# A change to a kernel

A Trainium2 kernel in raw Bass for eight cores. Each change is traced through the code before it is run; then its result is given, and at the end why.

## The inputs

From the reference program:

~~~python
D_MODEL = 1024
BATCH = 4
SEQ = 4096
DEPTH = 1
CTX_LEN = 256
GRID_W = 64
HG_HEADS = 8
HG_HEAD_DIM = 128
HG_WIDTH = HG_HEADS * HG_HEAD_DIM
CONV_WIDTH = 1024
CONV_K = 3
MIX_WIDTH = HG_WIDTH + CONV_WIDTH
HG_COLS = 5 * HG_WIDTH
CONV_COLS = 4 * CONV_WIDTH
IN_COLS = HG_COLS + CONV_COLS
CHUNK = 64
EPS = 1e-6
def setup_inputs(seed: int = 0) -> dict:
    key = jax.random.key(seed)
    ks = jax.random.split(key, 13)
    f32 = jnp.float32
    x = jax.random.normal(ks[0], (BATCH, SEQ, D_MODEL), f32)
    c = jax.random.normal(ks[1], (BATCH, D_MODEL), f32)
    ctx = jax.random.normal(ks[2], (BATCH, CTX_LEN, D_MODEL), f32)
    c_ctx = jax.random.normal(ks[3], (D_MODEL,), f32)
    norm_w = 1.0 + 0.02 * jax.random.normal(ks[4], (DEPTH, D_MODEL), f32)
    w_ada = 0.5 * D_MODEL ** -0.5 * jax.random.normal(ks[5], (DEPTH, D_MODEL, 3 * D_MODEL), f32)
    b_ada = 0.02 * jax.random.normal(ks[6], (DEPTH, 3 * D_MODEL), f32)
    w_in = D_MODEL ** -0.5 * jax.random.normal(ks[7], (DEPTH, D_MODEL, IN_COLS), f32)
    hg_lb_logits = 0.1 * jax.random.normal(ks[8], (2, DEPTH + 1, HG_WIDTH), f32)
    hg_onorm_w = 1.0 + 0.02 * jax.random.normal(ks[9], (DEPTH, HG_HEAD_DIM), f32)
    conv_w = CONV_K ** -0.5 * jax.random.normal(ks[10], (DEPTH, CONV_K, CONV_WIDTH), f32)
    w_out = MIX_WIDTH ** -0.5 * jax.random.normal(ks[11], (DEPTH, MIX_WIDTH, D_MODEL), f32)
    final_norm_w = 1.0 + 0.02 * jax.random.normal(ks[12], (D_MODEL,), f32)
    return {'x': x, 'c': c, 'ctx': ctx, 'c_ctx': c_ctx, 'norm_w': norm_w, 'w_ada': w_ada,
            'b_ada': b_ada, 'w_in': w_in, 'hg_lb_logits': hg_lb_logits, 'hg_onorm_w': hg_onorm_w,
            'conv_w': conv_w, 'w_out': w_out, 'final_norm_w': final_norm_w}
~~~

## The kernel

This version passes the check below. Parts that the changes do not touch are left out, as marked.

~~~python
import numpy as np
from contextlib import ExitStack
import concourse.bass as bass
import concourse.mybir as mybir
from concourse.bass_utils import run_bass_kernel_spmd
F32 = mybir.dt.float32
BF16 = mybir.dt.bfloat16
AF = mybir.ActivationFunctionType
ALU = mybir.AluOpType
EPS = 1e-6
class Cfg:
    def __init__(self, D=1024, NH=8, NCC=8, T_OWN=2048, T_PRE=2048, T_CTX=256, GRID_W=64):
        self.D, self.NH, self.NCC = D, NH, NCC
# ... lines 14 to 19 left out
def build(cfg):
    D, NH, NCC, KD, NM = cfg.D, cfg.NH, cfg.NCC, cfg.KD, cfg.NM
    T_OWN, T_PRE, T_CTX = cfg.T_OWN, cfg.T_PRE, cfg.T_CTX
    HALF, NHALF = cfg.HALF, cfg.NHALF
    NBO, NBP = T_OWN // 512, T_PRE // 512
    NCO, NCP, NCX = T_OWN // 128, T_PRE // 128, T_CTX // 128
# ... lines 26 to 40 left out
    wout_d = dt("w_out", [128, NM * D])
    fw_d = dt("fw_bc", [128, D])
    out_d = dt("out", [T_OWN, D], "ExternalOutput")
    pe, act, dve, pool, sp = nc.tensor, nc.scalar, nc.vector, nc.gpsimd, nc.sync
    with ExitStack() as es:
        names = """d_lbl d_misc d_fw d_c d_wada0 d_wada1 d_gb d_x0 d_x1 d_x2 d_x3 d_x4 d_x5 d_x6 d_x7
            d_wp0 d_wp1 d_wh0 d_wh1 d_wc0 d_wc1 d_wo0 d_wo1 d_wo2 d_wo3 d_xr0 d_xr1 d_xr2 d_out0 d_out1 d_out2
            g_const g_ones g_lf v_lb a_lb a_c v_c p_ada v_mod v_gate a_sq0 a_ln a_rstd v_xs p_xT a_ev v_ev
            p_z a_sg p_v v_v a_lf v_sc v_e1 a_e1 a_eb v_kh p_kT v_kt p_P v_S
# ... lines 50 to 62 stand in the diff
        modsb = sb(es, "modsb", [128, 2 * KD, 2]); gvec = sb(es, "gvec", [128, KD, 2])
        lbl = sb(es, "lbl", [128, 2, 2, NH]); lbd = sb(es, "lbd", [128, 2, NH])
        oml = sb(es, "oml", [128, 2, NH]); noml = sb(es, "noml", [128, 2, NH])
        onw = sb(es, "onw", [128, 1]); convw = sb(es, "convw", [128, 3, NCC])
        normw = sb(es, "normw", [128, KD]); badafm = sb(es, "badafm", [128, 2 * KD])
        ones_b = sb(es, "ones_b", [128, 128], BF16)
        pb = [es.enter_context(nc.psum_tensor(f"pb{i}", [128, 512], F32)) for i in range(8)]
# ... lines 70 to 84 left out
        for (xd, hT, TT, which, tbase) in segs:
# ... lines 86 to 95 left out
        def consts_pool(e):
            n = 0
            def step(inst):
                return inst.then_inc(S["g_const"], 1)
            step(e.memset(ident_f[:], 0.0))
            e.wait_ge(S["g_const"], 1)
            step(e.affine_select(out=ident_f[:], in_=ident_f[:], pattern=[[-1, 128]], compare_op=ALU.not_equal,
                                 fill=1.0, base=0, channel_multiplier=1))
            e.wait_ge(S["g_const"], 2)
            step(e.tensor_copy(out=ident_b[:], in_=ident_f[:]))
            step(e.memset(maskA, 1.0))
            step(e.memset(maskB, 1.0))
            step(e.memset(scanmask[:], 1.0))
            step(e.memset(ones_b[:], 1.0))
            e.wait_ge(S["g_const"], 7)
            step(e.affine_select(out=maskA, in_=maskA, pattern=[[1, 128]], compare_op=ALU.is_ge,
# ... lines 112 to 118 stand in the diff
            e.dma_start(out=convw[:].rearrange("p a b -> p (a b)"), in_=convw_d[:, :]).then_inc(S["d_misc"], 16)
            e.dma_start(out=normw[:], in_=normw_d[:, :]).then_inc(S["d_misc"], 16)
            e.dma_start(out=badafm[:], in_=badafm_d[:, :]).then_inc(S["d_misc"], 16)
# ... lines 122 to 132 left out
        def stageA_pe(e):
            e.wait_ge(S["v_c"], 2)
            for kind in range(2):
                e.wait_ge(S[f"d_wada{kind}"], 16)
                for jo in range(KD):
                    col = (kind * KD + jo) * 2
                    for ji in range(KD):
                        mm = e.matmul(pb[6][:, col:col + 2], lhsT=wada_sb[kind][:, ji, jo * 128:(jo + 1) * 128],
                                      rhs=sc2[:, ji, :], start=(ji == 0), stop=(ji == KD - 1))
                mm.then_inc(S["p_ada"], 1)
            e.wait_ge(S["d_wada0"], 32)
            for hf in range(NHALF):
                for ji in range(KD):
                    mm = e.matmul(pb[4 + hf][:, 0:HALF], lhsT=screp[:, ji, :], rhs=wada_sb[0][:, ji, hf * HALF:(hf + 1) * HALF],
                                  start=(ji == 0), stop=(ji == KD - 1))
                mm.then_inc(S["p_ada"], 1)
# ... lines 149 to 159 left out
        def stageA_act(e):
# ... lines 161 to 165 left out
            for gi, (xd, hT, which, xi0, t0, G) in enumerate(xgroups):
# ... lines 167 to 175 left out
                for j in range(0, KD, 2):
                    e.wait_ge(S["p_xT"], gi * KD + j + 1)
                    e.activation(out=hT_slice(hT, j, t0, G), in_=pb[0][:, 0:G * 128], func=AF.Identity,
                                 scale=gvec[:, j, which:which + 1], bias=modsb[:, j, which:which + 1]).then_inc(S["a_ev"], 1)
# ... lines 180 to 233 left out
        for hd in range(NH):
# ... lines 235 to 243 left out
        def stageB_pe(e):
            after_stageA(e)
            def state_part(gi, grp):
# ... lines 247 to 253 left out
                for bi, (hd, wg, hT, tok0, n, form, ld, si, vbuf, vt0, first, nv) in enumerate(grp):
# ... lines 255 to 260 left out
                    for i in range(nch):
                        mm = e.matmul(pb[5 + bi][:, 0:128], lhsT=ktokb[jj % 4][:, i, :], rhs=vbuf[:, vt0 + i, :],
                                      start=(i == 0), stop=(i == nch - 1))
                    mm.then_inc(S["p_P"], 1)
            for gi, grp in enumerate(all_groups):
                for bi, (hd, wg, hT, tok0, n, form, ld, si, vbuf, vt0, first, nv) in enumerate(grp):
# ... lines 267 to 271 left out
                    for j in range(KD):
                        mm = e.matmul(pb[jj % 4][:, 0:n], lhsT=wp[hd % 2][:, wg, j, :], rhs=hT[:, j, tok0:tok0 + n],
                                      start=(j == 0), stop=(j == KD - 1))
                    mm.then_inc(S["p_z"], 1)
                    if nv is not None:
                        if hd * NVJ + nv > 0:
                            e.wait_ge(S["v_v"], hd * NVJ + nv)
                        for i in range(n // 128):
                            for j in range(KD):
                                mm = e.matmul(pb[4][:, i * 128:(i + 1) * 128], lhsT=hT[:, j, tok0 + i * 128:tok0 + (i + 1) * 128],
# ... lines 282 to 286 left out
        def stageB_act(e):
            after_stageA(e)
            for gi, grp in enumerate(all_groups):
# ... lines 290 to 295 left out
                for bi, (hd, wg, hT, tok0, n, form, ld, si, vbuf, vt0, first, nv) in enumerate(grp):
# ... lines 297 to 300 left out
                    e.activation(out=lft[jj % 4][:, 1:n + 1], in_=sgt[jj % 4][:, 0:n], func=AF.Ln,
                                 scale=noml[:, ld, hd:hd + 1], bias=1.0).then_inc(S["a_lf"], 1)
# ... lines 303 to 313 left out
        def stageB_dve(e):
# ... lines 315 to 334 left out
            for gi, grp in enumerate(all_groups):
# ... lines 336 to 344 left out
                for bi, (hd, wg, hT, tok0, n, form, ld, si, vbuf, vt0, first, nv) in enumerate(grp):
# ... lines 346 to 350 left out
                    if form == "suf":
                        e.tensor_tensor_scan(out=bb[:, 0:n], data0=ones512[:, 0:n], data1=lf[:, 1:n + 1], initial=0.0,
                                             op0=ALU.mult, op1=ALU.add).then_inc(S["v_sc"], 1)
# ... lines 354 to 358 left out
                    else:
                        e.wait_ge(S["g_lf"], hd + 1)
                        e.tensor_tensor_scan(out=bb[:, 0:n], data0=lf[:, 0:n], data1=ones512[:, 0:n], initial=0.0,
                                             op0=ALU.add, op1=ALU.mult).then_inc(S["v_sc"], 1)
                for bi, (hd, wg, hT, tok0, n, form, ld, si, vbuf, vt0, first, nv) in enumerate(grp):
# ... lines 364 to 367 left out
                    e.scalar_tensor_tensor(out=khat[jj % 4][:, 0:n], in0=sgt[jj % 4][:, 0:n], scalar=oml[:, ld, hd:hd + 1],
                                           in1=bbt[jj % 4][:, 0:n], op0=ALU.mult, op1=ALU.mult).then_inc(S["v_kh"], 1)
# ... lines 370 to 392 left out
        U1 = NH * NBO
        ymixT = sb(es, "ymixT", [128, NM, T_OWN], BF16)
        wh = [sb(es, f"wh{i}", [128, 5 * KD * 128], BF16) for i in range(2)]
        wc = [sb(es, f"wc{i}", [128, 4 * KD * 128], BF16) for i in range(2)]
# ... lines 397 to 410 stand in the diff
        vh = sb(es, "vh", [128, NCO, 128], BF16)
        SpF = sb(es, "SpF", [128, NCO, 128], BF16); SpG = sb(es, "SpG", [128, 4, 128], BF16)
# ... lines 413 to 425 stand in the diff
            return 3 - t % 4 if (t // 4) % 2 else t % 4
        def dF(hd):
            return 0 if hd % 2 else 1
# ... lines 429 to 433 left out
        for s in range(NS):
            n, m, t = s, s - 1, s - 4
            kinds = []
            if s < NE:
                P1, CV = n < U1, 0 <= m < U1
# ... lines 439 to 450 left out
        def bank_of(kind, i):
            return PRJ[ring_at[(kind, i)] % 4]
# ... lines 453 to 458 left out
        wog = [wh[0][:, 0:4 * D]] + [hT_own[:, b, :, :].rearrange("p j t -> p (j t)") for b in range(3)]
        wo4 = [w.rearrange("p (m d) -> p m d", m=4) for w in wog]
        hT3 = hT_own[:, 3, :, :].rearrange("p j t -> p (j t)")
# ... lines 462 to 468 stand in the diff
        tiles = [4 * blk2(U1 - 4 + j) + i for j in range(4) for i in range(4)]
        MORD = list(range(NH - 1)) + list(range(NH, NM)) + [NH - 1]
        def stageC_pe(e):
            after_stageB(e)
            def proj(kind, i, w, b):
                bank = take_bank(e, kind, i)
                for j in range(KD):
                    mm = e.matmul(bank[:, :], lhsT=w[:, j, :], rhs=hT_own[:, b, j, :], start=(j == 0), stop=(j == KD - 1))
                mm.then_inc(S["p_" + kind], 1)
            def keysT(s, n, t):
                if s > 1:
                    e.wait_ge(S["a_kt"], s - 1)
                if t >= 0:
                    e.wait_ge(S["v_k"], 2 * unit_of(t) + 2)
                    for x in range(4):
                        c = 4 * blk2(t) + x
                        tr = e.transpose(out=KT[:, x * 128:(x + 1) * 128], in_=kh[:, 1 - dF(t // 4), c * 128:(c + 1) * 128], identity=ident_b[:])
                if n < U1:
                    e.wait_ge(S["v_k"], 2 * n + 1)
                    for x in range(4):
# ... lines 489 to 512 stand in the diff
                if 2 * t + p > 0:
                    e.wait_ge(S["v_m"], 2 * t + p)
                for x in range(2):
                    c = 4 * blk2(t) + 2 * p + x
                    for d in range(2):
                        mm = e.matmul(AT[:, (2 * x + d) * 128:(2 * x + d + 1) * 128], lhsT=kh[:, d, c * 128:(c + 1) * 128],
                                      rhs=qh[:, d, c * 128:(c + 1) * 128], start=True, stop=True)
                mm.then_inc(S["p_AT"], 1)
            def heads_out(t):
                hd, dG = t // 4, 1 - dF(t // 4)
                e.wait_ge(S["v_m"], 2 * t + 2)
                e.wait_ge(S["g_SF"], 4 * (unit_of(t) + 1))
                if t > 0:
                    e.wait_ge(S["v_fin"], t)
                for k, c in enumerate(order(dG, blk2(t))):
                    x = c % 4
                    o = OO[:, x * 128:(x + 1) * 128]
                    cs = slice(c * 128, (c + 1) * 128)
                    e.matmul(o, lhsT=vh[:, c, :], rhs=am[:, x // 2, x % 2, 0, :], start=True, stop=False)
                    e.matmul(o, lhsT=vh[:, c, :], rhs=am[:, x // 2, x % 2, 1, :], start=False, stop=False)
                    e.matmul(o, lhsT=SpF[:, c, :], rhs=qh[:, 1 - dG, cs], start=False, stop=False)
                    e.wait_ge(S["g_SG"], 4 * t + k + 1)
                    mm = e.matmul(o, lhsT=SpG[:, k, :], rhs=qh[:, dG, cs], start=False, stop=True)
                mm.then_inc(S["p_o"], 1)
# ... lines 537 to 543 stand in the diff
                if P1:
                    hd, b, w = n // 4, blk1(n), wh4[(n // 4) % 2]
                    if n % 4 == 0:
                        e.wait_ge(S[f"d_wh{hd % 2}"], 16 * (hd // 2 + 1))
                if CV:
                    cc, bm, wv = m // 4, blk1(m), wc4[(m // 4) % 2]
# ... lines 550 to 552 left out
                if P1:
                    proj("g", n, w[:, 3], b)
                if n >= 1:
# ... lines 556 to 568 stand in the diff
                    scores(t, 1)
                if CV:
                    proj("h", m, wv[:, 0], bm)
                if P1:
                    bank = take_bank(e, "v", n)
                    for x in range(4):
                        for j in range(KD):
                            mm = e.matmul(bank[:, x * 128:(x + 1) * 128], lhsT=hT_own[:, b, j, x * 128:(x + 1) * 128],
                                          rhs=w[:, 4, j, :], start=(j == 0), stop=(j == KD - 1))
                    mm.then_inc(S["p_v2"], 1)
# ... lines 579 to 586 left out
            for s in range(NE, NS):
                j, t = s - NE, s - 4
                P2 = t < U1
                for x in range(8):
                    q = 8 * j + x
                    i, hf = tiles[q // 2], q % 2
                    bank = take_bank(e, "out", q)
                    for k, mi in enumerate(MORD):
                        if q == 0 and mi % 4 == 0:
                            e.wait_ge(S[f"d_wo{mi // 4}"], 16)
                        if q == 0 and mi == NM - 1:
                            e.wait_ge(S["g_yc"], U1)
                        if x == 0 and mi == NH - 1:
                            e.wait_ge(S["g_y"], U1 - 3 + j)
                        mm = e.matmul(bank[:, :], lhsT=ymixT[:, mi, i * 128:(i + 1) * 128], rhs=wo4[mi // 4][:, mi % 4, hf * HALF:(hf + 1) * HALF],
                                      start=(k == 0), stop=(k == NM - 1))
                    mm.then_inc(S["p_out"], 1)
# ... lines 604 to 611 stand in the diff
                        heads_out(t)
                    if P2 and x == 4:
                        sumsq(t)
        def stageC_act(e):
            after_stageB(e)
            def keys_copy(s, n, t):
                e.wait_ge(S["p_kT2"], s)
                if n > 0 and s > 1:
                    e.wait_ge(S["p_PF"], min(n, U1))
                if t > 0:
                    e.wait_ge(S["p_PG"], t)
                lo, hi = (0 if t >= 0 else 4), (8 if n < U1 else 4)
                e.activation(out=kt[:, lo:hi, :], in_=KT[:, lo * 128:hi * 128].rearrange("p (a b) -> p a b", b=128), func=AF.Copy).then_inc(S["a_kt"], 1)
            def squares(t):
# ... lines 626 to 632 stand in the diff
                    e.wait_ge(S["g_y"], t)
                e.activation(out=rs[:], in_=bank_of("one", t)[:, :], func=AF.Ln, scale=1.0 / 128, bias=EPS).then_inc(S["a_rl"], 1)
                e.wait_ge(S["a_rl"], t + 1)
                e.activation(out=rs[:], in_=rs[:], func=AF.Exp, scale=-0.5).then_inc(S["a_rs"], 1)
            for s in range(NE):
                n, m, t = s, s - 1, s - 4
                P1, CV = n < U1, 0 <= m < U1
                hd, b = n // 4, blk1(n)
                if CV:
                    e.wait_ge(S["p_gt"], m + 1)
                    if m >= 2:
                        e.wait_ge(S["g_yc"], m - 1)
                    e.activation(out=cgt[m % 2][:], in_=bank_of("gt", m)[:, :], func=AF.Sigmoid).then_inc(S["a_sgt"], 1)
# ... lines 646 to 653 stand in the diff
                    e.wait_ge(S["p_z0"], n + 1)
                    if n > 0:
                        e.wait_ge(S["v_k"], 2 * n)
                    e.activation(out=sg[:, 0, :], in_=bank_of("z0", n)[:, :], func=AF.Sigmoid, scale=-1.0).then_inc(S["a_s0"], 1)
                    e.wait_ge(S["p_z1"], n + 1)
                    e.activation(out=sg[:, 1, :], in_=bank_of("z1", n)[:, :], func=AF.Sigmoid, scale=-1.0).then_inc(S["a_s1"], 1)
                    if n > 0:
# ... lines 661 to 670 stand in the diff
                if CV:
                    e.wait_ge(S["p_h"], m + 1)
# ... lines 673 to 678 stand in the diff
                    e.wait_ge(S["p_v2"], n + 1)
                    if t >= 0:
                        e.wait_ge(S["p_o"], t + 1)
                    e.activation(out=vh[:, 4 * b:4 * b + 4, :], in_=bank_of("v", n)[:, :].rearrange("p (a b) -> p a b", b=128),
                                 func=AF.Copy).then_inc(S["a_v"], 1)
                    e.wait_ge(S["v_sF"], n + 1)
                    if n >= 2:
                        e.wait_ge(S["v_UF"], 4 * (n - 1))
                        e.wait_ge(S["g_SF"], 4 * (n - 1))
                    e.activation(out=rF[n % 2][:], in_=sF[n % 2][:], func=AF.Exp).then_inc(S["a_rF"], 1)
                    if n % 4 == 3:
                        e.wait_ge(S["v_sG"], hd + 1)
                        if hd >= 2:
# ... lines 692 to 707 stand in the diff
                i, k = tiles[p], p % 3
                e.wait_ge(S["g_yx"], p + 1)
                if p == 0:
                    e.wait_ge(S["p_bg"], U1)
                e.activation(out=junk3, in_=yt[k], func=AF.Square, accum_out=fs[:, 0, p:p + 1]).then_inc(S["a_fsq"], 1)
                e.wait_ge(S["a_fsq"], p + 1)
                e.activation(out=fs[:, 1, p:p + 1], in_=fs[:, 0, p:p + 1], func=AF.Ln, scale=1.0 / D, bias=EPS).then_inc(S["a_fln"], 1)
                e.wait_ge(S["a_fln"], p + 1)
                e.activation(out=fs[:, 2, p:p + 1], in_=fs[:, 1, p:p + 1], func=AF.Exp, scale=-0.5).then_inc(S["a_frs"], 1)
# ... lines 717 to 730 left out
        def stageC_dve(e):
            after_stageB(e)
            e.wait_ge(S["g_const"], 9)
            e.wait_ge(S["g_bb"], 3)
            u3 = u[:].rearrange("p (r t) -> p r t", t=GW)
            a3 = acc[:].rearrange("p (r t) -> p r t", t=GW)
            def states_F(n):
# ... lines 738 to 740 left out
                for k, c in enumerate(order(dF(hd), blk1(n))):
                    v = 4 * n + k
                    cur = Sst[:, 2 * hd + dF(hd), :] if v % 16 == 0 else UF[:, (v - 1) % 2, :]
                    if v >= 2:
                        e.wait_ge(S["g_SF"], v)
                    if v > 0:
                        e.wait_ge(S["v_UF"], v)
                    e.scalar_tensor_tensor(out=UF[:, v % 2, :], in0=cur, scalar=rF[n % 2][:, c % 4:c % 4 + 1],
                                           in1=PP[:, (c % 4) * 128:(c % 4 + 1) * 128], op0=ALU.mult, op1=ALU.add).then_inc(S["v_UF"], 1)
            def states_G(t):
                hd = t // 4
                e.wait_ge(S["p_PG"], t + 1)
                e.wait_ge(S["a_rG"], hd + 1)
                for k, c in enumerate(order(1 - dF(hd), blk2(t))):
                    v = 4 * t + k
                    cur = Sst[:, 2 * hd + 1 - dF(hd), :] if v % 16 == 0 else UG[:, (v - 1) % 2, :]
                    if v >= 2:
                        e.wait_ge(S["g_SG"], v)
                    if v > 0:
                        e.wait_ge(S["v_UG"], v)
                    e.scalar_tensor_tensor(out=UG[:, v % 2, :], in0=cur, scalar=rG[hd % 2][:, c:c + 1],
                                           in1=PP[:, (c % 4) * 128:(c % 4 + 1) * 128], op0=ALU.mult, op1=ALU.add).then_inc(S["v_UG"], 1)
            def mask_scores(t, p):
                e.wait_ge(S["p_AT"], 2 * t + p + 1)
                if t > 0:
                    e.wait_ge(S["p_o"], t)
                e.tensor_tensor(out=am[:, p].rearrange("p x d c -> p x (d c)"), in0=AT[:, :].rearrange("p (x y) -> p x y", x=2),
                                in1=mask2[:].rearrange("p (o a) b -> p o (a b)", o=1).to_broadcast([128, 2, 256]),
                                op=ALU.mult).then_inc(S["v_m"], 1)
            def finish(t):
                e.wait_ge(S["a_rs"], t + 1)
# ... lines 772 to 805 stand in the diff
                    e.wait_ge(S["a_sgt"], m + 1)
# ... lines 807 to 850 stand in the diff
                if hf == 0 and p >= 3:
                    e.wait_ge(S["v_ot"], p - 2)
                e.tensor_tensor(out=yt[p % 3][:, hf * HALF:(hf + 1) * HALF], in0=bank_of("out", q)[:, 0:HALF],
                                in1=gate_bc[:, hf * HALF:(hf + 1) * HALF], op=ALU.mult).then_inc(S["v_yt"], 1)
            def scaled(p):
                if p == 0:
                    e.wait_ge(S["d_fw"], 16)
                if p < 3:
                    e.wait_ge(S["p_bg"], U1)
# ... lines 860 to 862 left out
                e.scalar_tensor_tensor(out=ot[p % 3], in0=yt[p % 3], scalar=fs[:, 2, p:p + 1], in1=fw_bc,
                                       op0=ALU.mult, op1=ALU.mult).then_inc(S["v_ot"], 1)
            taps(U1 - 1)
            finish(NE - 5)
            e.wait_ge(S["v_gate"], NHALF)
            e.wait_ge(S["p_v2"], U1)
            e.wait_ge(S["g_q"], 2 * U1)
            for s in range(NE, NS):
                j, t = s - NE, s - 4
                P2 = t < U1
                gated(4 * j, 0)
                if j > 0:
# ... lines 875 to 882 stand in the diff
                scaled(4 * j)
                gated(4 * j + 1, 1)
# ... lines 885 to 892 left out
            scaled(NCO - 1)
        def stageC_pool(e):
# ... lines 895 to 899 left out
            def load_wo(g):
                e.dma_start(out=wog[g], in_=wout_d[:, 4 * g * D:4 * (g + 1) * D], max_dma_last_dim=4096).then_inc(S[f"d_wo{g}"], 16)
# ... lines 902 to 908 stand in the diff
            def states_F(n):
                hd = n // 4
# ... lines 911 to 913 left out
                for k, c in enumerate(order(dF(hd), blk1(n))):
                    v = 4 * n + k
                    cur = Sst[:, 2 * hd + dF(hd), :] if v % 16 == 0 else UF[:, (v - 1) % 2, :]
                    if v % 16 != 0:
                        e.wait_ge(S["v_UF"], v)
                    e.tensor_scalar(out=SpF[:, c, :], in0=cur, scalar1=rF[n % 2][:, c % 4:c % 4 + 1], scalar2=0.0,
                                    op0=ALU.mult, op1=ALU.add).then_inc(S["g_SF"], 1)
            def states_G(t):
                hd = t // 4
                e.wait_ge(S["a_rG"], hd + 1)
                if t > 0:
                    e.wait_ge(S["p_o"], t)
                for k, c in enumerate(order(1 - dF(hd), blk2(t))):
                    v = 4 * t + k
                    cur = Sst[:, 2 * hd + 1 - dF(hd), :] if v % 16 == 0 else UG[:, (v - 1) % 2, :]
                    if v % 16 != 0:
                        e.wait_ge(S["v_UG"], v)
                    e.tensor_scalar(out=SpG[:, k, :], in0=cur, scalar1=rG[hd % 2][:, c:c + 1], scalar2=0.0,
                                    op0=ALU.mult, op1=ALU.add).then_inc(S["g_SG"], 1)
            def gate_out(t):
                hd, tk = t // 4, slice(blk2(t) * 512, (blk2(t) + 1) * 512)
                e.wait_ge(S["v_fin"], t + 1)
                e.tensor_tensor(out=ymixT[:, hd, tk], in0=rs[:], in1=ymixT[:, hd, tk], op=ALU.mult).then_inc(S["g_y"], 1)
            def conv_out(m):
                tk = slice(blk1(m) * 512, (blk1(m) + 1) * 512)
                e.wait_ge(S["v_t3"], m + 1)
# ... lines 940 to 955 stand in the diff
                hd, b = n // 4, blk1(n)
                if n % 4 == 1 and n >= 5 and hd + 1 < NH:
                    e.wait_ge(S["p_v2"], 4 * hd)
                    load_wh(hd + 1)
                if s % 4 == 2 and s >= 6 and (s - 2) // 4 + 1 < NCC:
                    e.wait_ge(S["p_bg"], 4 * ((s - 2) // 4))
                    load_wc((s - 2) // 4 + 1)
                if s == U1 - 3:
                    e.wait_ge(S["p_v2"], U1 - 4)
                    load_wo(0)
                if s >= U1 - 2:
# ... lines 967 to 995 stand in the diff
                e.tensor_tensor(out=yt[p % 3], in0=yt[p % 3], in1=xr[p % 3], op=ALU.add).then_inc(S["g_yx"], 1)
            conv_out(U1 - 1)
            gate_out(NE - 5)
            for s in range(NE, NS):
                j, t = s - NE, s - 4
                P2 = t < U1
                if j > 0:
                    residual(4 * j - 1)
                if P2:
                    states_G(t)
# ... lines 1006 to 1011 left out
        def stageC_sp(e):
            after_stageB(e)
            e.wait_ge(S["v_k"], 2 * U1)
            e.dma_start(out=fw_bc, in_=fw_d[:, :]).then_inc(S["d_fw"], 16)
            def load_x(p):
                i = tiles[p]
                if p >= 3:
                    e.wait_ge(S["g_yx"], p - 2)
                elif p < 2:
                    e.wait_ge(S["p_bg"], U1 - 4)
                else:
                    e.wait_ge(S["g_q"], 2 * U1)
# ... lines 1024 to 1032 left out
            for k in range(3):
                e.wait_ge(S[f"d_out{k}"], 16 * len(range(k, NCO, 3)))
# ... lines 1035 to 1040 left out
def host_prep(cfg, inp, b, s, HGW, CW):
    D, NH, NCC, KD, NM = cfg.D, cfg.NH, cfg.NCC, cfg.KD, cfg.NM
# ... lines 1043 to 1079 left out
    for hd in range(NH):
        h0 = hd * 128
        wpre[hd, :, 0], wpre[hd, :, 1], wpre[hd, :, 2] = grp(o_zA + h0), grp(o_zB + h0), grp(o_i + h0)
        for gi, off in enumerate([o_q, o_zA, o_zB, o_g, o_i]):
# ... lines 1084 to 1117 left out
~~~

## The check

Each version is built for the chip and then run in the instruction-level simulator with its race detector on. The run must end, and the outputs must be finite and agree with the reference within bounds. A version can fail by a data race, a semaphore race, a deadlock, NaN or inf, wrong values, a read of memory that it has not written, or a refusal by the build. The simulator fills memory that was never written with NaN and refuses most reads of bytes that still belong to an earlier tile. The race detector takes semaphore waits and drains, with what follows from them, as order. Queue order serves between TensorE's matmuls and transposes, except in the row-tile case below; on another engine it does not order a compute instruction's write after an earlier compute instruction's read, whatever the distance. It also counts as data races, when nothing orders them, two engines on one PSUM bank and 32-partition quadrant, reads included; two matmuls from different row tiles of one tiling mode into one bank and quadrant; and two Pool instructions in which different Q7 cores both read or both write the same 16 partitions, the cores being counted from each operand's start partition. A wait on an engine's compute instruction covers its earlier compute instructions. Most reads of SBUF or PSUM bytes last written under another tensor's name are refused, padding included.

## Change 1, to the kernel above

~~~diff
--- before.py
+++ after.py
@@ -50,13 +50,13 @@
             p_gt p_g p_z0 p_z1 p_q p_h p_v2 p_cg p_one p_bg p_kT2 p_PF p_PG p_AT p_o p_out
             a_sgt a_sgg a_kt a_s0 a_s1 a_ln2 a_q a_hs a_sq a_v a_rF a_rG a_ep a_en a_rl a_rs a_fsq a_fln a_frs
             v_k v_c1 v_c2 v_t2 v_t3 v_sil v_fin v_UF v_UG v_m v_sc2 v_mr v_sF v_sG v_u v_yt v_ot
-            g_bb g_q g_yc g_SF g_SG g_y g_sub g_acc g_yx""".split()
+            g_bb g_q g_yc g_SF g_SG g_y g_acc g_yx""".split()
         S = {n: es.enter_context(nc.semaphore(n)) for n in names}
         sb = lambda st, n, s, d=F32: st.enter_context(nc.sbuf_tensor("s_" + n, s, d))
         ident_f = sb(es, "ident_f", [128, 128]); ident_b = sb(es, "ident_b", [128, 128], BF16)
         mask2 = sb(es, "mask2", [128, 2, 128])
         maskA = mask2[:, 0, :]; maskB = mask2[:, 1, :]
-        scanmask = sb(es, "scanmask", [128, 516])
+        scanmask = sb(es, "scanmask", [128, 260])
         hT_own = sb(es, "hT_own", [128, NBO, KD, 512], BF16)
         Sst = sb(es, "Sst", [128, 2 * NH, 128])
         gate_bc = sb(es, "gate_bc", [128, D])
@@ -112,7 +112,7 @@
                                  fill=0.0, base=0, channel_multiplier=-1))
             step(e.affine_select(out=maskB, in_=maskB, pattern=[[-1, 128]], compare_op=ALU.is_ge,
                                  fill=0.0, base=0, channel_multiplier=1))
-            step(e.memset(scanmask[:].rearrange("p (c t) -> p c t", t=129)[:, :, 0:1], 0.0))
+            step(e.memset(scanmask[:].rearrange("p (c t) -> p c t", t=65)[:, :, 0:1], 0.0))
         def stageA_sp(e):
             e.dma_start(out=lbl[:].rearrange("p a b c -> p (a b c)"), in_=lbl_d[:, :]).then_inc(S["d_lbl"], 16)
             e.dma_start(out=onw[:], in_=onw_d[:, :]).then_inc(S["d_misc"], 16)
@@ -397,14 +397,14 @@
         wh4 = [t[:].rearrange("p (g j c) -> p g j c", g=5, j=KD) for t in wh]
         wc4 = [t[:].rearrange("p (g j c) -> p g j c", g=4, j=KD) for t in wc]
         sg = sb(es, "sg", [128, 2, 512])
-        BB = sb(es, "BB", [128, 2, 4, 129])
+        BB = sb(es, "BB", [128, 2, 524])
         EP = sb(es, "EP", [128, 2, 512])
-        EN = BB[:].rearrange("p a b c -> p (a b c)")[:, 0:1024].rearrange("p (a b) -> p a b", a=2)
+        EN = sb(es, "EN", [128, 2, 512])
         qf = sb(es, "qf", [128, 512])
-        sgg = sb(es, "sgg", [128, 512])
+        sgg = EP[:, 0, :]
         u = sb(es, "u", [128, 512]); acc = sb(es, "acc", [128, 512])
         cgt = [sb(es, f"cgt{i}", [128, 512]) for i in range(2)]
-        mid = sb(es, "mid", [128, 2, NCO + 2]); rest = sb(es, "rest", [128, 2, NCO + 2])
+        nmid = sb(es, "nmid", [128, 2, NCO + 2]); rest = sb(es, "rest", [128, 2, NCO + 2])
         sF = [sb(es, f"sF{i}", [128, 4]) for i in range(2)]; rF = [sb(es, f"rF{i}", [128, 4]) for i in range(2)]
         sG = sb(es, "sG", [128, NCO]); rG = [sb(es, f"rG{i}", [128, NCO]) for i in range(2)]
         kh = sb(es, "kh", [128, 2, T_OWN], BF16); qh = sb(es, "qh", [128, 2, T_OWN], BF16)
@@ -413,13 +413,23 @@
         kt = sb(es, "kt", [128, 8, 128], BF16)
         UF = sb(es, "UF", [128, 2, 128]); UG = sb(es, "UG", [128, 2, 128])
         am = sb(es, "am", [128, 2, 2, 2, 128], BF16)
-        sq = sb(es, "sq", [128, 512], BF16)
+        sq = acc[:, 0:256].bitcast(BF16)
         rs = sb(es, "rs", [128, 512])
         PRJ = pb[0:4]
         KT = pb[4][:, :].bitcast(BF16)
         PP, AT, OO = pb[5], pb[6], pb[7]
         NS = U1 + 5
         NE = U1 + 1
+        HB = 261
+        def lf_view(k):
+            return BB[:, k, 0:2 * HB + 2].rearrange("p (h s) -> p h s", s=HB + 1)[:, :, 0:260].rearrange("p h (c t) -> p h c t", t=65)[:, :, :, 0:64]
+        def b_view(k, d):
+            return BB[:, k, 1 - d:1 - d + 2 * HB].rearrange("p (h s) -> p h s", s=HB)[:, :, 0:260].rearrange("p h (c t) -> p h c t", t=65)[:, :, :, 0:64]
+        def b_col(k, base):
+            return BB[:, k, base:base + 260].rearrange("p (c t) -> p c t", t=65)[:, :, 0] if base + 260 <= 524 else \
+                BB[:, k, base - 64:base + 196].rearrange("p (c t) -> p c t", t=65)[:, :, 64]
+        def by_half(ap):
+            return ap.rearrange("p (c h t) -> p h c t", h=2, t=64)
         def blk1(n):
             return n % 4 if (n // 4) % 2 else 3 - n % 4
         def blk2(t):
@@ -462,7 +472,7 @@
         yt = [wh[1][:, 0:2 * D].bitcast(F32), wh[1][:, 2 * D:4 * D].bitcast(F32), hT3[:, 0:2 * D].bitcast(F32)]
         junk3 = hT3[:, 2 * D:4 * D].bitcast(F32)
         xr = [wc[0][:, 0:2 * D].bitcast(F32), wc[0][:, 2 * D:4 * D].bitcast(F32),
-              BB[:].rearrange("p a b c -> p (a b c)")[:, 0:D]]
+              BB[:].rearrange("p a b -> p (a b)")[:, 0:D]]
         ot = [wc[1][:, 0:2 * D].bitcast(F32), wc[1][:, 2 * D:4 * D].bitcast(F32), EP[:].rearrange("p a b -> p (a b)")]
         fw_bc = sg[:].rearrange("p a b -> p (a b)")
         fs = sb(es, "fs", [128, 3, NCO])
@@ -489,24 +499,22 @@
                         c = 4 * blk1(n) + x
                         tr = e.transpose(out=KT[:, (4 + x) * 128:(5 + x) * 128], in_=kh[:, dF(n // 4), c * 128:(c + 1) * 128], identity=ident_b[:])
                 tr.then_inc(S["p_kT2"], 1)
+            def outer_G(n, t):
+                e.wait_ge(S["a_kt"], t + 4)
+                e.wait_ge(S["v_UF"], min(4 * n, 4 * U1))
+                for x in range(4):
+                    mm = e.matmul(PP[:, x * 128:(x + 1) * 128], lhsT=kt[:, x, :], rhs=vh[:, 4 * blk2(t) + x, :], start=True, stop=True)
+                mm.then_inc(S["p_PG"], 1)
             def outer_F(n, t):
                 e.wait_ge(S["a_kt"], n + 1)
                 e.wait_ge(S["a_v"], n + 1)
-                if t > 0:
-                    e.wait_ge(S["v_UG"], 4 * t)
+                if t >= 0:
+                    e.wait_ge(S["v_UG"], 4 * t + 4)
                 if n > 0:
                     e.wait_ge(S["v_UF"], 4 * n)
                 for x in range(4):
                     mm = e.matmul(PP[:, x * 128:(x + 1) * 128], lhsT=kt[:, 4 + x, :], rhs=vh[:, 4 * blk1(n) + x, :], start=True, stop=True)
                 mm.then_inc(S["p_PF"], 1)
-            def outer_G(n, t):
-                e.wait_ge(S["a_kt"], t + 4)
-                e.wait_ge(S["v_UF"], min(4 * (n + 1), 4 * U1))
-                if t > 0:
-                    e.wait_ge(S["v_UG"], 4 * t)
-                for x in range(4):
-                    mm = e.matmul(PP[:, x * 128:(x + 1) * 128], lhsT=kt[:, x, :], rhs=vh[:, 4 * blk2(t) + x, :], start=True, stop=True)
-                mm.then_inc(S["p_PG"], 1)
             def scores(t, p):
                 e.wait_ge(S["v_k"], 2 * unit_of(t) + 2)
                 e.wait_ge(S["g_q"], 2 * unit_of(t) + 2)
@@ -537,7 +545,7 @@
             def sumsq(t):
                 bank = take_bank(e, "one", t)
                 e.wait_ge(S["a_sq"], t + 1)
-                e.matmul(bank[:, :], lhsT=ones_b[:], rhs=sq[:], start=True, stop=True).then_inc(S["p_one"], 1)
+                e.matmul(bank[:, :], lhsT=ones_b[:], rhs=sq, start=True, stop=True).then_inc(S["p_one"], 1)
             for s in range(NE):
                 n, m, t = s, s - 1, s - 4
                 P1, CV = n < U1, 0 <= m < U1
@@ -556,13 +564,14 @@
                     keysT(s, n - 1, t)
                 if P1:
                     proj("z0", n, w[:, 1 + dF(hd)], b)
-                if n >= 1:
-                    outer_F(n - 1, t)
+                if t >= 0:
+                    outer_G(n - 1, t)
                 if P1:
                     proj("z1", n, w[:, 2 - dF(hd)], b)
                 if t >= 0:
                     scores(t, 0)
-                    outer_G(n - 1, t)
+                if n >= 1:
+                    outer_F(n - 1, t)
                 if P1:
                     proj("q", n, w[:, 0], b)
                 if t >= 0:
@@ -604,8 +613,8 @@
                     if P2 and x == 0:
                         keysT(s, U1, t)
                     if P2 and x == 1:
+                        outer_G(U1, t)
                         scores(t, 0)
-                        outer_G(U1, t)
                     if P2 and x == 2:
                         scores(t, 1)
                     if P2 and x == 3:
@@ -626,7 +635,8 @@
                 e.wait_ge(S["p_o"], t + 1)
                 if t > 0:
                     e.wait_ge(S["p_one"], t)
-                e.activation(out=sq[:], in_=OO[:, :], func=AF.Square).then_inc(S["a_sq"], 1)
+                e.wait_ge(S["g_yc"], min(t + 3, U1))
+                e.activation(out=sq, in_=OO[:, :], func=AF.Square).then_inc(S["a_sq"], 1)
             def rstd_heads(t):
                 e.wait_ge(S["p_one"], t + 1)
                 if t > 0:
@@ -646,8 +656,9 @@
                 if P1:
                     e.wait_ge(S["p_g"], n + 1)
                     if n > 0:
-                        e.wait_ge(S["v_sil"], n)
-                    e.activation(out=sgg[:], in_=bank_of("g", n)[:, :], func=AF.Sigmoid).then_inc(S["a_sgg"], 1)
+                        e.wait_ge(S["v_k"], 2 * n)
+                        e.wait_ge(S["g_q"], 2 * n)
+                    e.activation(out=sgg, in_=bank_of("g", n)[:, :], func=AF.Sigmoid).then_inc(S["a_sgg"], 1)
                 if n >= 1:
                     keys_copy(s, n - 1, t)
                 if P1:
@@ -661,10 +672,13 @@
                         e.wait_ge(S["g_q"], 2 * n)
                     else:
                         e.wait_ge(S["g_bb"], 3)
+                    if n > 0:
+                        e.wait_ge(S["v_mr"], 4 * n)
+                        e.wait_ge(S["a_en"], 2 * n)
                     for k in range(2):
                         d = dF(hd) if k == 0 else 1 - dF(hd)
                         e.wait_ge(S[f"a_s{k}"], n + 1)
-                        e.activation(out=BB[:, k, :, 1:129], in_=sg[:, k, :].rearrange("p (c t) -> p c t", t=128), func=AF.Ln,
+                        e.activation(out=lf_view(k), in_=by_half(sg[:, k, :]), func=AF.Ln,
                                      scale=noml[:, d, hd:hd + 1], bias=1.0).then_inc(S["a_ln2"], 1)
                     e.wait_ge(S["p_q"], n + 1)
                     e.activation(out=qf[:], in_=bank_of("q", n)[:, :], func=AF.Copy).then_inc(S["a_q"], 1)
@@ -673,6 +687,14 @@
                     if m > 0:
                         e.wait_ge(S["v_c2"], m)
                     e.activation(out=u[:], in_=bank_of("h", m)[:, :], func=AF.Copy).then_inc(S["a_hs"], 1)
+                if P1:
+                    for k in range(2):
+                        d = dF(hd) if k == 0 else 1 - dF(hd)
+                        e.wait_ge(S["v_sc2"], 4 * n + 2 * k + 2)
+                        if k == 0:
+                            e.wait_ge(S["v_sil"], n + 1)
+                        e.activation(out=by_half(EP[:, k, :]), in_=b_view(k, d), func=AF.Exp).then_inc(S["a_ep"], 1)
+                        e.activation(out=by_half(EN[:, k, :]), in_=b_view(k, d), func=AF.Exp, scale=-1.0).then_inc(S["a_en"], 1)
                 if t >= 0:
                     squares(t)
                 if P1:
@@ -692,16 +714,6 @@
                             e.wait_ge(S["v_UG"], 16 * (hd - 1))
                             e.wait_ge(S["g_SG"], 16 * (hd - 1))
                         e.activation(out=rG[hd % 2][:], in_=sG[:], func=AF.Exp).then_inc(S["a_rG"], 1)
-                    e.wait_ge(S["g_sub"], 2 * n + 2)
-                    for k in range(2):
-                        off = 1 if (dF(hd) if k == 0 else 1 - dF(hd)) == 0 else 0
-                        e.activation(out=EP[:, k, :].rearrange("p (c t) -> p c t", t=128), in_=BB[:, k, :, off:off + 128],
-                                     func=AF.Exp).then_inc(S["a_ep"], 1)
-                    e.wait_ge(S["a_ep"], 2 * n + 2)
-                    for k in range(2):
-                        off = 1 if (dF(hd) if k == 0 else 1 - dF(hd)) == 0 else 0
-                        e.activation(out=BB[:, k, :, off:off + 128], in_=BB[:, k, :, off:off + 128],
-                                     func=AF.Exp, scale=-1.0).then_inc(S["a_en"], 1)
                 if t >= 0:
                     rstd_heads(t)
             def rstd_rows(p):
@@ -772,34 +784,30 @@
                 e.scalar_tensor_tensor(out=rs[:], in0=OO[:, :], scalar=onw[:, 0:1], in1=rs[:], op0=ALU.mult, op1=ALU.mult).then_inc(S["v_fin"], 1)
             def keys(n):
                 hd = n // 4
-                e.wait_ge(S["a_en"], 2 * n + 2)
                 if n >= 4:
                     e.wait_ge(S["p_AT"], 2 * (n - 4) + 2)
                     e.wait_ge(S["p_kT2"], n)
                 for k in range(2):
                     d = dF(hd) if k == 0 else 1 - dF(hd)
-                    off = 1 - d
-                    dec = EP[:, k, :].rearrange("p (c t) -> p c t", t=128) if d == 1 else BB[:, k, :, off:off + 128]
-                    e.scalar_tensor_tensor(out=kh[:, d, blk1(n) * 512:(blk1(n) + 1) * 512].rearrange("p (c t) -> p c t", t=128),
-                                           in0=sg[:, k, :].rearrange("p (c t) -> p c t", t=128), scalar=oml[:, d, hd:hd + 1],
-                                           in1=dec, op0=ALU.mult, op1=ALU.mult).then_inc(S["v_k"], 1)
+                    e.wait_ge(S["a_en"], 2 * n + k + 1)
+                    e.scalar_tensor_tensor(out=kh[:, d, blk1(n) * 512:(blk1(n) + 1) * 512], in0=sg[:, k, :],
+                                           scalar=oml[:, d, hd:hd + 1], in1=EP[:, k, :] if d == 1 else EN[:, k, :],
+                                           op0=ALU.mult, op1=ALU.mult).then_inc(S["v_k"], 1)
             def taps(m):
                 cc = m // 4
+                e.wait_ge(S["p_bg"], m + 1)
+                e.wait_ge(S["v_t2"], m + 1)
+                e.tensor_tensor(out=cgt[m % 2][:], in0=bank_of("bg", m)[:, :], in1=cgt[m % 2][:], op=ALU.mult).then_inc(S["v_t3"], 1)
                 e.wait_ge(S["g_acc"], m + 1)
                 e.scalar_tensor_tensor(out=a3[:, :, 1:GW], in0=u3[:, :, 0:GW - 1], scalar=convw[:, 0, cc:cc + 1], in1=a3[:, :, 1:GW],
                                        op0=ALU.mult, op1=ALU.add).then_inc(S["v_c1"], 1)
                 e.wait_ge(S["v_c1"], m + 1)
                 e.scalar_tensor_tensor(out=a3[:, :, 0:GW - 1], in0=u3[:, :, 1:GW], scalar=convw[:, 2, cc:cc + 1], in1=a3[:, :, 0:GW - 1],
                                        op0=ALU.mult, op1=ALU.add).then_inc(S["v_c2"], 1)
-                e.wait_ge(S["p_bg"], m + 1)
-                e.wait_ge(S["v_t2"], m + 1)
-                e.tensor_tensor(out=cgt[m % 2][:], in0=bank_of("bg", m)[:, :], in1=cgt[m % 2][:], op=ALU.mult).then_inc(S["v_t3"], 1)
             for s in range(NE):
                 n, m, t = s, s - 1, s - 4
                 P1, CV = n < U1, 0 <= m < U1
                 hd, b = n // 4, blk1(n)
-                if n >= 1:
-                    keys(n - 1)
                 if m >= 1:
                     taps(m - 1)
                 if CV:
@@ -807,44 +815,47 @@
                     e.tensor_tensor(out=cgt[m % 2][:], in0=bank_of("gt", m)[:, :], in1=cgt[m % 2][:], op=ALU.mult).then_inc(S["v_t2"], 1)
                 if P1:
                     e.wait_ge(S["a_sgg"], n + 1)
-                    e.tensor_tensor(out=ymixT[:, hd, b * 512:(b + 1) * 512], in0=bank_of("g", n)[:, :], in1=sgg[:], op=ALU.mult).then_inc(S["v_sil"], 1)
+                    e.tensor_tensor(out=ymixT[:, hd, b * 512:(b + 1) * 512], in0=bank_of("g", n)[:, :], in1=sgg, op=ALU.mult).then_inc(S["v_sil"], 1)
                 if t >= 1:
                     finish(t - 1)
+                if t >= 0:
+                    states_G(t)
+                    mask_scores(t, 0)
                 if n >= 1:
                     states_F(n - 1)
                 if t >= 0:
-                    mask_scores(t, 0)
-                    states_G(t)
                     mask_scores(t, 1)
                 if P1:
                     for k in range(2):
                         e.wait_ge(S["a_ln2"], 2 * n + k + 1)
-                        X = BB[:, k].rearrange("p c t -> p (c t)")
-                        e.tensor_tensor_scan(out=X, data0=X, data1=scanmask[:, :], initial=0.0, op0=ALU.add, op1=ALU.mult).then_inc(S["v_sc2"], 1)
-                        e.wait_ge(S["v_sc2"], 2 * n + k + 1)
-                        e.tensor_copy(out=mid[:, k, 1 + 4 * b:5 + 4 * b], in_=BB[:, k, :, 64]).then_inc(S["v_mr"], 1)
-                        e.tensor_tensor(out=rest[:, k, 1 + 4 * b:5 + 4 * b], in0=BB[:, k, :, 128], in1=BB[:, k, :, 64],
-                                        op=ALU.subtract).then_inc(S["v_mr"], 1)
+                        X0, X1 = BB[:, k, 0:260][:, ::-1], BB[:, k, HB:HB + 260]
+                        e.tensor_tensor_scan(out=X0, data0=scanmask[:, :], data1=X0, initial=0.0, op0=ALU.mult, op1=ALU.subtract).then_inc(S["v_sc2"], 1)
+                        e.tensor_tensor_scan(out=X1, data0=scanmask[:, :], data1=X1, initial=0.0, op0=ALU.mult, op1=ALU.add).then_inc(S["v_sc2"], 1)
+                        e.wait_ge(S["v_sc2"], 4 * n + 2 * k + 2)
+                        e.tensor_copy(out=nmid[:, k, 1 + 4 * b:5 + 4 * b], in_=b_col(k, 0)).then_inc(S["v_mr"], 1)
+                        e.tensor_copy(out=rest[:, k, 1 + 4 * b:5 + 4 * b], in_=b_col(k, HB + 64)).then_inc(S["v_mr"], 1)
                     e.wait_ge(S["v_mr"], 4 * n + 4)
                     if n >= 2:
                         e.wait_ge(S["a_rF"], n - 1)
                     if dF(hd) == 0:
-                        e.tensor_tensor(out=sF[n % 2][:], in0=mid[:, 0, 1 + 4 * b:5 + 4 * b], in1=rest[:, 0, 4 * b:4 * b + 4],
-                                        op=ALU.add).then_inc(S["v_sF"], 1)
+                        e.tensor_tensor(out=sF[n % 2][:], in0=rest[:, 0, 4 * b:4 * b + 4], in1=nmid[:, 0, 1 + 4 * b:5 + 4 * b],
+                                        op=ALU.subtract).then_inc(S["v_sF"], 1)
                     else:
-                        e.tensor_tensor(out=sF[n % 2][:], in0=rest[:, 0, 1 + 4 * b:5 + 4 * b], in1=mid[:, 0, 2 + 4 * b:6 + 4 * b],
-                                        op=ALU.add).then_inc(S["v_sF"], 1)
+                        e.tensor_tensor(out=sF[n % 2][:], in0=rest[:, 0, 1 + 4 * b:5 + 4 * b], in1=nmid[:, 0, 2 + 4 * b:6 + 4 * b],
+                                        op=ALU.subtract).then_inc(S["v_sF"], 1)
                     if n % 4 == 3:
                         if hd > 0:
                             e.wait_ge(S["a_rG"], hd)
                         if dF(hd) == 1:
-                            e.tensor_tensor(out=sG[:], in0=mid[:, 1, 1:NCO + 1], in1=rest[:, 1, 0:NCO], op=ALU.add).then_inc(S["v_sG"], 1)
+                            e.tensor_tensor(out=sG[:], in0=rest[:, 1, 0:NCO], in1=nmid[:, 1, 1:NCO + 1], op=ALU.subtract).then_inc(S["v_sG"], 1)
                         else:
-                            e.tensor_tensor(out=sG[:], in0=rest[:, 1, 1:NCO + 1], in1=mid[:, 1, 2:NCO + 2], op=ALU.add).then_inc(S["v_sG"], 1)
+                            e.tensor_tensor(out=sG[:], in0=rest[:, 1, 1:NCO + 1], in1=nmid[:, 1, 2:NCO + 2], op=ALU.subtract).then_inc(S["v_sG"], 1)
                 if CV:
                     e.wait_ge(S["p_cg"], m + 1)
                     e.wait_ge(S["a_hs"], m + 1)
                     e.tensor_tensor(out=u[:], in0=bank_of("cg", m)[:, :], in1=u[:], op=ALU.mult).then_inc(S["v_u"], 1)
+                if P1:
+                    keys(n)
             def gated(p, hf):
                 q = 2 * p + hf
                 e.wait_ge(S["p_out"], q + 1)
@@ -875,8 +886,8 @@
                     scaled(4 * j - 1)
                 gated(4 * j, 1)
                 if P2:
+                    states_G(t)
                     mask_scores(t, 0)
-                    states_G(t)
                 gated(4 * j + 1, 0)
                 if P2:
                     mask_scores(t, 1)
@@ -902,7 +913,7 @@
             load_wh(0)
             load_wc(0)
             e.memset(BB[:], 0.0).then_inc(S["g_bb"], 1)
-            e.memset(mid[:], 0.0).then_inc(S["g_bb"], 1)
+            e.memset(nmid[:], 0.0).then_inc(S["g_bb"], 1)
             e.memset(rest[:], 0.0).then_inc(S["g_bb"], 1)
             load_wh(1)
             load_wc(1)
@@ -940,16 +951,14 @@
                 e.tensor_tensor(out=ymixT[:, NH + m // 4, tk], in0=acc[:], in1=cgt[m % 2][:], op=ALU.mult).then_inc(S["g_yc"], 1)
             def queries(n):
                 hd, b = n // 4, blk1(n)
-                e.wait_ge(S["a_en"], 2 * n + 2)
+                e.wait_ge(S["v_k"], 2 * n + 2)
                 e.wait_ge(S["a_q"], n + 1)
                 if n >= 4:
                     e.wait_ge(S["p_o"], n - 3)
                 for k in range(2):
                     d = dF(hd) if k == 0 else 1 - dF(hd)
-                    off = 1 - d
-                    dec = EP[:, k, :].rearrange("p (c t) -> p c t", t=128) if d == 0 else BB[:, k, :, off:off + 128]
-                    e.tensor_tensor(out=qh[:, d, b * 512:(b + 1) * 512].rearrange("p (c t) -> p c t", t=128),
-                                    in0=qf[:].rearrange("p (c t) -> p c t", t=128), in1=dec, op=ALU.mult).then_inc(S["g_q"], 1)
+                    e.tensor_tensor(out=qh[:, d, b * 512:(b + 1) * 512], in0=qf[:],
+                                    in1=EP[:, k, :] if d == 0 else EN[:, k, :], op=ALU.mult).then_inc(S["g_q"], 1)
             for s in range(NE):
                 n, m, t = s, s - 1, s - 4
                 P1, CV = n < U1, 0 <= m < U1
@@ -967,29 +976,24 @@
                     e.wait_ge(S["p_bg"], s - 1)
                     e.wait_ge(S["p_v2"], s - 1)
                     load_wo(s - U1 + 3)
-                if n >= 1:
-                    queries(n - 1)
                 if m >= 1:
                     conv_out(m - 1)
+                if t >= 0:
+                    states_G(t)
+                if t >= 1:
+                    gate_out(t - 1)
                 if n >= 1:
                     states_F(n - 1)
-                if t >= 1:
-                    gate_out(t - 1)
-                if t >= 0:
-                    states_G(t)
-                if P1:
-                    for k in range(2):
-                        off = 1 if (dF(hd) if k == 0 else 1 - dF(hd)) == 0 else 0
-                        e.wait_ge(S["v_mr"], 4 * n + 2 * k + 2)
-                        e.tensor_tensor(out=BB[:, k, :, off:off + 128], in0=BB[:, k, :, off:off + 128],
-                                        in1=mid[:, k, 1 + 4 * b:5 + 4 * b].rearrange("p (c o) -> p c o", o=1).to_broadcast([128, 4, 128]),
-                                        op=ALU.subtract).then_inc(S["g_sub"], 1)
                 if CV:
                     e.wait_ge(S["v_u"], m + 1)
                     if m > 0:
                         e.wait_ge(S["g_yc"], m)
+                    if t >= 0:
+                        e.wait_ge(S["p_one"], t + 1)
                     e.tensor_scalar(out=acc[:], in0=u[:], scalar1=convw[:, 1, m // 4:m // 4 + 1], scalar2=0.0,
                                     op0=ALU.mult, op1=ALU.add).then_inc(S["g_acc"], 1)
+                if P1:
+                    queries(n)
             def residual(p):
                 e.wait_ge(S["v_yt"], 2 * p + 2)
                 e.wait_ge(S[f"d_xr{p % 3}"], 16 * (p // 3 + 1))
~~~

### Trace

1. The diff in order.
- Names: `g_sub` goes. `scanmask` shrinks 516 to 260, and its zeros move from every 129 to every 65.
- Buffers: `BB` becomes [128,2,524]; `EN` becomes its own tensor; `sgg` aliases `EP[:,0,:]`; `sq` aliases `acc[:,0:256]` as BF16; `mid` becomes `nmid`.
- New views: `lf_view`, `b_view`, `b_col`, `by_half`; `xr[2]` is regrouped.
- PE: `outer_G` now precedes `outer_F`, both on bank `PP`, with changed `v_UF`/`v_UG` waits. The tail swaps `outer_G` and `scores`.
- ACT: `squares` gains a `g_yc` wait, `sgg` waits on `v_k`/`g_q`, Ln gains `v_mr`/`a_en`, and the exponentials move earlier.
- DVE: `keys(n)` moves to the end of its own step, `taps` is reordered, `states_G` moves earlier, and two scans run per direction.
- Pool: `queries` moves to the step end, the `g_sub` subtraction goes, and the `acc` write gains a `p_one` wait.

2. Do the new scan layouts compute the same decays? `lf_view` writes 65c+t and 262+65c+t, t=0..63. `X0` is 0..259 reversed, so scan index 0 is position 259, a pad holding 0. State is mask*state − X, so position 65c+t gets minus the sum from t to 63, and pad 65c+64 gets 0. `X1` starts at 261, a pad, and adds forward. `b_view` with d=1 reads 65c+t and 261+65c+t (exclusive); with d=0 each moves by one (inclusive), ending below 523. `b_col(k,0)` reads 65c, which is −mid. `b_col(k,325)` fails 585<=524 and reads 261+65c+64, the rest sum. `sF = rest − nmid` equals the old mid+rest. Closed.

3. Who writes each byte first? Pads of `BB` come from `memset(BB[:],0.0)`, waited for through `g_bb` 3, and are rewritten as 0 by each scan. `nmid` and `rest` are also memset. `EN` is written before `keys` reads it through `a_en` 2n+k+1. Space changes by −1024 (`scanmask`), −2048 (`sgg`), −1024 (`sq`), +4096 (`EN`), +64 (`BB`): +64 bytes per partition. The total cannot be formed from the printed lines. All views keep one partition dim and at most three free dims.

4. Is the `sgg`/`EP` alias ordered? For n=1, ACT waits `v_k` 2 and `g_q` 2, so both readers of unit 0's `EP` and `EN` are done. DVE's `v_k` also follows its earlier `v_sil`. The k=0 exponential waits `v_sil` n+1, after DVE has read `sgg`. At the tail, DVE waits `g_q` 2*U1 before `ot[2]` reuses `EP`, and `xr[2]` waits the same count before reusing `BB`. Closed.

5. Is `PP` safe in its new order? At s=5 (t=1, n=5), `outer_G(4,1)` waits `v_UF` 16, DVE's last read in step 4, which follows `states_G(0)`. `outer_F(4,1)` waits `v_UG` 8. In the tail `outer_G(U1,t)` no longer waits `v_UG` 4t. The previous `heads_out(t-1)` waited `v_m` 2t, and DVE issues those masks after `states_G(t-1)`; a wait covers earlier instructions of that engine. Closed.

6. Can the moved work form a cycle? At s=6 (n=6, m=5, t=2), Pool's `queries(6)` needs `p_o` 3, the heads output of t=2 in the same step. That needs `g_SG` 12, `g_SF` and `v_m` 6, which are issued before `queries(6)` and `keys(6)`. Pool's `acc` write needs `p_one` 3, which needs `a_sq` 3, which needs `g_yc` 5; `conv_out(4)` gives that earlier in Pool's step. ACT's exponentials need scans whose own wait is only for Ln, behind DVE's `states_G`, `states_F` and masks of that step. No cycle appears in the printed lines; `take_bank` and PE lines 579–586 are left out.

7. Does the reordered `taps` keep its consumers ordered? The old code issued `v_c1`, `v_c2`, then the `cgt` product raising `v_t3`. The new order is `v_t3`, then `e.wait_ge(S["g_acc"], m + 1)`, `v_c1`, `v_c2`. Pool's consumer is:
`def conv_out(m):`
`tk = ...`
`e.wait_ge(S["v_t3"], m + 1)`
and, as the hunk's first line numbered 940, `e.tensor_tensor(out=ymixT[:, NH + m // 4, tk], in0=acc[:], in1=cgt[m % 2][:], ...)`. Counting from `def states_F` at 909 puts the wait at 939, so no hidden line lies between. Formerly `v_t3` came last on DVE and covered both `acc` updates. Now it covers neither.

8. Does another Pool wait cover `v_c2`? At s=2, m=1, DVE runs `taps(0)`: `v_t3` 1, then the two writes into `acc`. Before `conv_out(0)` Pool has waited at step 1 for `v_u` 1 and `v_k` 4 (`queries(1)`); both DVE instructions come before `taps(0)`, which opens step 2. Step 2's printed lines before `conv_out(0)` add no wait. So Pool's read of `acc` is ordered after neither `v_c1` 1 nor `v_c2` 1. The `v_t3` product could only precede them. A middle trip, s=6, repeats this: `conv_out(4)` waits `v_t3` 5 while `v_c2` 5 is due later. There, earlier Pool waits on load guards (`p_bg`, `p_v2`) concern PE work from earlier steps. The last trip, `conv_out(U1 - 1)` after the loop, is the same shape.

9. Does `g_yc` lose more? `squares(t)` writes `sq` over `acc` after `g_yc` min(t+3,U1). In the main loop ACT has also waited `v_c2` m for `u`, so DVE's updates are finished. In the tail `g_yc` U1 no longer implies `v_c2` U1, and the `u` wait reached only U1−1, a second weak place. Pool's next `acc` write waits `v_u`, a DVE instruction after `taps`, so that one is ordered.

10. Weighing. The arithmetic, the aliases, `PP` and liveness close. Every `conv_out` reads `acc` beside DVE's two unordered in-place updates, starting with the first unit. The Trainium skill's architecture page says engines run in parallel and synchronise only through semaphores, and none stands here. Values may also be wrong where Pool reads early, but the detector needs only the missing order. The forecast is a data race between DVE's tap writes and Pool's `conv_out` read of `acc`.

Verdict before the run: it fails with a data race (chance of passing: 4 in 100).

### Result

The version failed with a data race.

~~~text
RaceCondition: Single-core race (core 0)
READ(s_acc) without proper synchronization with prior op WRITE(s_acc) which is Pool instruction #45, but this READ is only synchronized with Pool instructions through #43.
Prior Instruction I-114 :  PL TensorScalarPtr out=[dt.float32@s_acc_set:[[512, 128], [1, 512]]] in=[dt.float32@s_u_set:[[512, 128], [1, 512]], dt.float32@s_convw_set+8:[[24, 128], [1, 1]], 0] op0=AluOpType.mult reverse0=False op1=AluOpType.add reverse1=False apply_transpose=False is_tensor_scalar_addr=False is_scalar_tensor_tensor=False is_tensor_tensor_scan=False negate_second_output=False  update:S[g_acc]++1
Current Instruction I-120 :  PL TensorTensor out=[dt.bfloat16@s_ymixT_set+17920:[[32768, 128], [1, 512]]] in=[dt.float32@s_acc_set:[[512, 128], [1, 512]], dt.float32@s_cgt0_set:[[512, 128], [1, 512]]] op=AluOpType.mult  update:S[g_yc]++1
~~~

## Trying a fix

Steps 7 and 8 found it. I-120 is `conv_out(0)`; the reported write is Pool's own `acc` write I-114 (`g_acc`), formerly chained through the taps to `v_t3`. Waiting for `v_c2` restores that chain, covers both DVE updates, repairs step 9's tail and keeps the new `taps` order.

~~~diff
--- before.py
+++ after.py
@@ -949,4 +949,5 @@
                 tk = slice(blk1(m) * 512, (blk1(m) + 1) * 512)
                 e.wait_ge(S["v_t3"], m + 1)
+                e.wait_ge(S["v_c2"], m + 1)
                 e.tensor_tensor(out=ymixT[:, NH + m // 4, tk], in0=acc[:], in1=cgt[m % 2][:], op=ALU.mult).then_inc(S["g_yc"], 1)
             def queries(n):
~~~

`v_c2` m+1 follows `g_acc` m+1, both tap updates and the `cgt` product, so every `conv_out` reads finished bytes, and `g_yc` again covers them for `squares`. Pool issues that `g_acc` one step earlier, so the wait adds no cycle, and no space changes. The remaining risk is a fault that this early stop hid, in the scans, the aliases or the left-out `take_bank`; the trace's closed steps make a pass likely. Chance of passing: 85 in 100.

The patched version passed the check.

The pass confirms the missing order on `acc` and, in the simulator, that no second fault or deadlock follows; the patched version was not run on a chip. The patch cures the fault and keeps the new `taps` order. The older `v_t3` wait becomes redundant, since DVE issues that product before `v_c2`. "repairs step 9's tail" is false: `heads_out(t)` waits `v_m` 2t+2, a mask issued after `taps(U1 - 1)`, so the tail was already ordered.

## Why change 1 failed

By the check's rule, queue order outside TensorE does not order two compute instructions' accesses to the same bytes when one of them writes, so Pool's read needs a wait or an explicit drain that reaches Pool's own earlier write. In the kernel before the change, `v_t3` came last in `taps`, behind the `g_acc` wait, and supplied it.

A chip would be harmed too, through DVE's tap updates, which Pool can read before they land (not run). The Pool pair alone is likely milder, since both operands span the same partitions.

The trace in hindsight. Steps 7 and 8 decided it. They name DVE's two updates; the message names Pool's own write, which the same move exposed and the trace overlooked.

Step 9 is false at "a second weak place", because the masks that `squares(t)` follows in the tail come after the last taps.

Step 6 rested on left-out `take_bank` and PE lines. The patched version, which differs by one wait, shows no deadlock there, and the layouts, aliases and `PP` order of steps 2 to 5 hold in the simulator.

To carry over. When an instruction that raises a semaphore is moved earlier on its engine, list every read and write that its old place covered for each waiter, the waiter's own earlier ones included. Wherever the waiter's later accesses conflict with one of them, check that a remaining wait, or another order that the check accepts, reaches it.
